# A change to a kernel

A Trainium2 kernel in Tile for eight cores. Each change is traced through the code before it is run; then its result is given, and at the end why.

## The inputs

From the reference program:

~~~python
D_MODEL = 1024
BATCH = 1
SEQ = 512
DEPTH = 1
HEAD_DIM = 64
MOBA_HEADS = D_MODEL // (2 * HEAD_DIM)
DIFF_HEADS = D_MODEL // (4 * HEAD_DIM)
MOBA_WIDTH = MOBA_HEADS * HEAD_DIM
DIFF_QK_WIDTH = DIFF_HEADS * 2 * HEAD_DIM
DIFF_V_DIM = 2 * HEAD_DIM
DIFF_WIDTH = DIFF_HEADS * DIFF_V_DIM
MIX_WIDTH = MOBA_WIDTH + DIFF_WIDTH
IN_PROJ_WIDTH = 3 * MOBA_WIDTH + 2 * DIFF_QK_WIDTH + DIFF_WIDTH
MOBA_BLOCK = 256
MOBA_TOPK = 3
MOBA_QCHUNK = 32
DENSE_QBLOCK = 128
FFN_HIDDEN = ((8 * D_MODEL + 3 * 256 - 1) // (3 * 256)) * 256
ROPE_THETA = 10000.0
RMS_EPS = 1e-6
kernel_name = "hymba_moba_diffattn_swiglu"
_drawn_inputs = setup_float32
def setup_float32(seed: int = 0) -> dict:
    key = jax.random.key(0)
    ks = jax.random.split(key, 17)
    f32 = jnp.float32
    def nrm(k, shape, scale):
        return jax.random.normal(k, shape, f32) * scale
    def gain(k, shape):
        return 1.0 + 0.02 * jax.random.normal(k, shape, f32)
    L = DEPTH
    return {
        "x": jax.random.normal(ks[0], (BATCH, SEQ, D_MODEL), f32),
        "attn_norm": gain(ks[1], (L, D_MODEL)),
        "w_in": nrm(ks[2], (L, D_MODEL, IN_PROJ_WIDTH), D_MODEL ** -0.5),
        "moba_q_norm": gain(ks[3], (L, HEAD_DIM)),
        "moba_k_norm": gain(ks[4], (L, HEAD_DIM)),
        "diff_q_norm": gain(ks[5], (L, HEAD_DIM)),
        "diff_k_norm": gain(ks[6], (L, HEAD_DIM)),
        "lambda_q1": nrm(ks[7], (L, HEAD_DIM), 0.1),
        "lambda_k1": nrm(ks[8], (L, HEAD_DIM), 0.1),
        "lambda_q2": nrm(ks[9], (L, HEAD_DIM), 0.1),
        "lambda_k2": nrm(ks[10], (L, HEAD_DIM), 0.1),
        "diff_subln": gain(ks[11], (L, DIFF_V_DIM)),
        "w_out": nrm(ks[12], (L, MIX_WIDTH, D_MODEL), MIX_WIDTH ** -0.5),
        "ffn_norm": gain(ks[13], (L, D_MODEL)),
        "w_gate": nrm(ks[14], (L, D_MODEL, FFN_HIDDEN), D_MODEL ** -0.5),
        "w_up": nrm(ks[15], (L, D_MODEL, FFN_HIDDEN), D_MODEL ** -0.5),
        "w_down": nrm(ks[16], (L, FFN_HIDDEN, D_MODEL), FFN_HIDDEN ** -0.5),
    }
def setup_float32(seed=0):
    import zlib
    import numpy as np
    out = dict(_drawn_inputs(seed))
    spreads = {}
    factors = {'attn_norm': 2.757,
     'moba_q_norm': 8.0,
     'moba_k_norm': 8.0,
     'diff_q_norm': 4.857,
     'diff_k_norm': 4.754,
     'lambda_k1': 2.926,
     'lambda_q2': 7.528,
     'lambda_k2': 8.0,
     'diff_subln': 4.741,
     'ffn_norm': 4.152}
    for name, (base, spread) in spreads.items():
        noise = np.random.default_rng([zlib.crc32(name.encode()), seed]).standard_normal(out[name].shape)
        drawn = base * np.exp(spread * noise) if base else spread * noise
        out[name] = __import__('jax').numpy.asarray(drawn.astype(out[name].dtype))
    for name, factor in factors.items():
        out[name] = (out[name] * factor).astype(out[name].dtype)
    return out
def setup_inputs():
    return {k: jnp.asarray(v).astype(jnp.bfloat16) for k, v in setup_float32(0).items()}
~~~

## The kernel

This version passes the check below.

~~~python
import math
import ml_dtypes
import numpy as np
import concourse.bass as bass
from concourse import mybir
BF = mybir.dt.bfloat16
F16 = mybir.dt.float16
F32 = mybir.dt.float32
ACT = mybir.ActivationFunctionType
ALU = mybir.AluOpType
AX = mybir.AxisListType
P = 128
EPS = 1e-6
GROUPS = [list(range(8))]
HALF = 1408
CHUNKS = [(0, 512), (512, 512), (1024, 384)]
def input_shard_spec():
    return {
        "w_gate": (None, None, "hbm"),
        "w_up": (None, None, "hbm"),
        "w_down": (None, "hbm", None),
    }
def _tables():
    pos = np.arange(512, dtype=np.float64)
    inv = 1.0 / (10000.0 ** (np.arange(0, 64, 2) / 64.0))
    ang = inv[:, None] * pos[None, :]
    cos = np.tile(np.cos(ang), (4, 1))
    sin = np.tile(np.sin(ang), (4, 1))
    t16 = np.concatenate([cos[:, :256], sin[:, :256], cos[:, 256:], sin[:, 256:]], axis=1).astype(np.float16)
    perm = np.zeros((P, P))
    for b in range(2):
        for i in range(32):
            perm[b * 64 + 32 + i, b * 64 + i] = -1.0
            perm[b * 64 + i, b * 64 + 32 + i] = 1.0
    ones = np.ones((P, P))
    blk = np.zeros((P, P))
    blk[:64, :64] = 1.0 / 64
    blk[64:, 64:] = 1.0 / 64
    i = np.arange(P)
    mq = np.where(i[None, :] > i[:, None], -1e30, 0.0)
    tb = np.concatenate([ones, blk, perm, mq], axis=1).astype(ml_dtypes.bfloat16)
    return t16, tb, np.eye(P).astype(ml_dtypes.bfloat16)
class _Plan:
    LAT = {"pe": 0.2, "act": 0.15, "dve": 0.14, "pool": 0.15, "dma": 0.0}
    def __init__(self, banks):
        self.ops, self.banks = {}, banks
    def add(self, name, eng, deps, fn, alloc=None, uses=(), extra=0.0):
        self.ops[name] = dict(eng=eng if isinstance(eng, dict) else {eng[0]: eng[1]}, deps=list(deps), fn=fn,
                              alloc=alloc, uses=([alloc] if alloc else []) + list(uses), extra=extra)
    def arrive(self, name, t):
        self.ops[name] = dict(at=t, deps=[])
    def run(self):
        ops, tail = self.ops, {}
        order = list(ops)
        succ = {n: [] for n in order}
        for n in order:
            for d in ops[n]["deps"]:
                succ[d].append(n)
        def path(n):
            if n not in tail:
                o = ops[n]
                own = 0.0 if "at" in o else min(o["eng"].values()) + 0.15 + o["extra"]
                tail[n] = own + max([path(s) for s in succ[n]], default=0.0)
            return tail[n]
        users = {}
        for n in order:
            for b in ops[n].get("uses", ()):
                users.setdefault(b, []).append(n)
        done = {n: (ops[n]["at"], "dma") for n in order if "at" in ops[n]}
        free, allocs = {}, []
        left = [n for n in order if n not in done]
        while left:
            best = None
            for n in left:
                o = ops[n]
                if any(d not in done for d in o["deps"]):
                    continue
                slot = 0.0
                if o["alloc"] and len(allocs) >= self.banks:
                    old = users[allocs[len(allocs) - self.banks]]
                    if any(u not in done for u in old):
                        continue
                    slot = max(done[u][0] for u in old) + 0.15
                for e, dur in o["eng"].items():
                    t = max([slot, free.get(e, 0.0)] + [
                        done[d][0] + (0.0 if done[d][1] == e == "pe" else self.LAT[done[d][1]]) for d in o["deps"]])
                    key = (t if len(o["eng"]) == 1 else t + dur - min(o["eng"].values()))
                    cand = (key - 0.12 * path(n), n, e, t, dur)
                    if best is None or cand[0] < best[0]:
                        best = cand
            assert best is not None, left
            _, n, e, t, dur = best
            o = ops[n]
            if o["alloc"]:
                allocs.append(o["alloc"])
            o["fn"](e)
            done[n] = (t + dur, e)
            free[e] = t + dur
            left.remove(n)
def _after(tc, inst, *deps):
    for d in deps:
        tc.add_manual_dep(
            inst.ins, d.ins.name,
            mybir.DependencyInfo(mybir.DependencyClass.Sync, mybir.DependencyReason.DATA), reason="order of loads")
def kernel(tc, ins, outs):
    nc = tc.nc
    with tc.manual_schedule():
        _body(tc, nc, ins, outs)
def _body(tc, nc, ins, outs):
    x = ins["x"][0]
    out = outs[0][0]
    t16_np, tb_np, id_np = _tables()
    t16_d = nc.inline_tensor(t16_np, name="t16")
    tb_d = nc.inline_tensor(tb_np, name="tb")
    id_d = nc.inline_tensor(id_np, name="idt")
    with (
        tc.sbuf_pool(name="wts", bufs=1) as wp,
        tc.sbuf_pool(name="acts", bufs=1) as ap_,
        tc.sbuf_pool(name="work", bufs=3) as wk,
        tc.psum_pool(name="ps", bufs=8) as pp,
    ):
        def bank(name, dt=F32):
            return pp.tile([P, 2048 // (4 if dt == F32 else 2)], dt, name=name, tag="bank")
        idt = wp.tile([P, P], BF, name="idt")
        nc.scalar.dma_start(out=idt[:], in_=id_d[:, :])
        ident = idt[:]
        va = wp.tile([8, P], BF, name="va")
        nc.gpsimd.dma_start(out=va[:], in_=ins["attn_norm"][0].rearrange("(k p) -> k p", p=P))
        nc.scalar.preload_act_table_set("natural_log_exp_and_others")
        dummy = wp.tile([P, 512], BF, name="dummy")
        nc.vector.memset(dummy[:], 0.0)
        xt = [ap_.tile([P, 1024], BF, name=f"x{t}") for t in range(4)]
        def load_x(t):
            nc.sync.dma_start(out=xt[t][:], in_=x[t * P:(t + 1) * P, :])
        load_x(0)
        load_x(1)
        pid = nc.sync.partition_id()
        off64 = nc.sync.snap(pid * 64)
        off128 = nc.sync.snap((pid // 2) * 128)
        w3 = ins["w_in"][0].rearrange("(k p) e -> p k e", p=P)
        wraw = wp.tile([P, 8, 448], BF, name="wraw")
        def load_w(dst, seg):
            nc.sync.dma_start(out=wraw[:, :, dst:dst + 64], in_=w3[:, :, seg * 512:(seg + 1) * 512][:, :, bass.ds(off64, 64)])
        t16 = wp.tile([P, 2, 2, 256], F16, name="t16")
        tb = wp.tile([P, 4, P], BF, name="tb")
        load_w(0, 0)
        load_w(64, 3)
        vq = wp.tile([2, P], BF, name="vq")
        nc.gpsimd.dma_start(out=vq[0:1, 0:64], in_=ins["moba_q_norm"][0:1, :])
        nc.gpsimd.dma_start(out=vq[0:1, 64:128], in_=ins["diff_q_norm"][0:1, :])
        nc.gpsimd.dma_start(out=vq[1:2, 0:64], in_=ins["moba_k_norm"][0:1, :])
        nc.gpsimd.dma_start(out=vq[1:2, 64:128], in_=ins["diff_k_norm"][0:1, :])
        load_w(128, 1)
        load_w(192, 4)
        nc.sync.dma_start(out=t16[:, 0], in_=t16_d[:, 0:512].rearrange("p (a b) -> p a b", a=2))
        nc.sync.dma_start(out=tb[:].rearrange("p a b -> p (a b)"), in_=tb_d[:, :])
        load_x(2)
        load_x(3)
        load_w(256, 2)
        nc.sync.dma_start(out=wraw[:, :, 320:448], in_=w3[:, :, 2560:3072][:, :, bass.ds(off128, 128)])
        nc.sync.dma_start(out=t16[:, 1], in_=t16_d[:, 512:1024].rearrange("p (a b) -> p a b", a=2))
        ones, blk, perm, mq = (tb[:, i, :] for i in range(4))
        vb = wp.tile([9, P], BF, name="vb")
        lv = wp.tile([P, 4, 64], BF, name="lv")
        xr = ap_.tile([P, 1024], BF, name="xr")
        nc.sync.dma_start(out=vb[0:8, :], in_=ins["ffn_norm"][0].rearrange("(k p) -> k p", p=P))
        nc.sync.dma_start(out=vb[8:9, :], in_=ins["diff_subln"][0:1, :])
        for i, nm in enumerate(("lambda_q1", "lambda_k1", "lambda_q2", "lambda_k2")):
            nc.sync.dma_start(out=lv[:, i, :], in_=ins[nm][0:1, :].broadcast_to([P, 64]))
        nc.sync.dma_start(out=xr[:], in_=x[bass.ds(off128, P), :])
        wo = wp.tile([P, 8, 1024], BF, name="wo")
        wo_d = ins["w_out"][0].rearrange("(k p) e -> p k e", p=P)
        for k in (4, 0):
            nc.sync.dma_start(out=wo[:, k:k + 4, :], in_=wo_d[:, k:k + 4, :])
        vm = ap_.tile([P, 4, 64], BF, name="vm")
        vd = ap_.tile([P, 4, 128], BF, name="vd")
        qz = [ap_.tile([P, 512], F16, name=f"qz{m}") for m in range(2)]
        nc.gpsimd.memset(qz[0][64:128, :], 0.0)
        nc.gpsimd.memset(qz[1][0:64, :], 0.0)
        mh = wp.tile([P, 4], F32, name="mh")
        nc.vector.memset(mh[:], -0.5)
        pw = bank("pw")
        for i in range(5):
            nc.tensor.matmul(pw[:], lhsT=dummy[:, 0:P], rhs=dummy[:], start=True, stop=True)
        plan = _Plan(8)
        add = plan.add
        B = {}
        for nm, t in (("x0", 2.8), ("x1", 3.8), ("wq", 5.3), ("wk", 6.8), ("t16a", 7.1), ("tb", 7.5), ("x2", 8.3),
                      ("x3", 9.1), ("wv", 11.3), ("t16b", 11.7), ("va", 3.0), ("vq", 4.8), ("vb", 12.0), ("lv", 13.0)):
            plan.arrive(nm, t)
        def E(e):
            return nc.vector if e == "dve" else nc.gpsimd
        def scaled(e, dst, src, s):
            if e == "act":
                return nc.scalar.activation(dst, src, ACT.Copy, scale=s)
            return nc.vector.tensor_scalar(out=dst, in0=src, scalar1=s, scalar2=None, op0=ALU.mult)
        def take(name, dt=F32):
            B[name] = bank(name.split(".")[0], dt)
            return B[name]
        ga = wp.tile([P, 8], F32, name="ga")
        add("vaT", ("pe", 0.05), ["va"], lambda e: nc.tensor.transpose(take("pv", BF)[:, 0:8], va[:], ident[0:8, 0:8]), alloc="pv")
        add("ga", ("dve", 0.07), ["vaT"], lambda e: nc.vector.tensor_scalar(
            out=ga[:], in0=B["pv"][:, 0:8], scalar1=1.0 / 16, scalar2=None, op0=ALU.mult), uses=["pv"])
        gb = wp.tile([P, 2], F32, name="gb")
        def f_gb(e):
            nc.vector.tensor_scalar(out=gb[:, 0:1], in0=B["pgb"][:, 0:1], scalar1=0.125, scalar2=None, op0=ALU.mult)
            nc.vector.tensor_copy(gb[:, 1:2], B["pgb"][:, 1:2])
        add("vqT", ("pe", 0.05), ["vq"], lambda e: nc.tensor.transpose(take("pgb", BF)[:, 0:2], vq[:], ident[0:2, 0:2]), alloc="pgb")
        add("gb", ("dve", 0.14), ["vqT"], f_gb, uses=["pgb"])
        gf = wp.tile([P, 9], F32, name="gf")
        def f_gf(e):
            nc.vector.tensor_copy(gf[:, 0:8], B["pgf"][:, 0:8])
            nc.vector.tensor_scalar(out=gf[:, 8:9], in0=B["pgf"][:, 8:9], scalar1=0.8, scalar2=None, op0=ALU.mult)
        add("vbT", ("pe", 0.05), ["vb"], lambda e: nc.tensor.transpose(take("pgf", BF)[:, 0:9], vb[:], ident[0:9, 0:9]), alloc="pgf")
        add("gf", ("dve", 0.14), ["vbT"], f_gf, uses=["pgf"])
        gsub = gf[:, 8:9]
        xT = ap_.tile([P, 8, 512], F16, name="xT")
        ss = ap_.tile([P, 4], F32, name="ss")
        mse = ap_.tile([P, 4], F32, name="mse")
        rs = ap_.tile([P, 4], F32, name="rs")
        epsd = ap_.tile([P, 4, P], BF, name="epsd")
        def f_ssq(t):
            def f(e):
                sq = wk.tile([P, 1024], BF, name="sqx")
                if e == "act":
                    nc.scalar.activation(sq[:], xt[t][:], ACT.Square, accum_out=ss[:, t:t + 1])
                else:
                    nc.vector.scalar_tensor_tensor(out=sq[:], in0=xt[t][:], scalar=1.0, in1=xt[t][:], op0=ALU.mult, op1=ALU.mult, accum_out=ss[:, t:t + 1])
            return f
        def f_xp(h, j, t):
            def f(e):
                if t == 0:
                    take(f"pt.{h}{j}", BF)
                for i in range(2):
                    k = 2 * j + i
                    nc.tensor.transpose(
                        B[f"pt.{h}{j}"][:, i * 512 + t * P:i * 512 + (t + 1) * P], xt[2 * h + t][:, k * P:(k + 1) * P], ident)
            return f
        def f_xe(h, j):
            def f(e):
                for i in range(2):
                    k = 2 * j + i
                    scaled(e, xT[:, k, h * 256:(h + 1) * 256], B[f"pt.{h}{j}"][:, i * 512:i * 512 + 256], ga[:, k:k + 1])
            return f
        def f_mse(t):
            return lambda e: nc.vector.tensor_scalar(
                out=mse[:, t:t + 1], in0=ss[:, t:t + 1], scalar1=1.0 / (1024 * 256), scalar2=EPS / 256, op0=ALU.mult, op1=ALU.add)
        def f_epsd(t):
            return lambda e: E(e).tensor_scalar(out=epsd[:, t, :], in0=ident, scalar1=mse[:, t:t + 1], scalar2=EPS, op0=ALU.mult, op1=ALU.mult)
        def f_rs(t):
            return lambda e: nc.gpsimd.tensor_tensor(out=rs[:, t:t + 1], in0=mse[:, t:t + 1], in1=mh[:, 0:1], op=ALU.pow)
        for t in range(4):
            add(f"ssq{t}", {"act": 1.04, "dve": 1.14}, [f"x{t}"], f_ssq(t))
            add(f"mse{t}", ("dve", 0.07), [f"ssq{t}"], f_mse(t))
            add(f"epsd{t}", ("pool", 0.25), [f"mse{t}"], f_epsd(t))
            add(f"rs{t}", ("pool", 0.5), [f"mse{t}"], f_rs(t))
        for h in range(2):
            for j in range(4):
                b = f"pt.{h}{j}"
                add(f"xp{h}{j}0", ("pe", 0.13), [f"x{2 * h}"], f_xp(h, j, 0), alloc=b)
                add(f"xp{h}{j}1", ("pe", 0.13), [f"x{2 * h + 1}", f"xp{h}{j}0"], f_xp(h, j, 1), uses=[b])
                add(f"xe{h}{j}", {"dve": 0.52, "act": 0.72}, [f"xp{h}{j}1", "ga"], f_xe(h, j), uses=[b])
        kT = ap_.tile([P, 512], F16, name="kT")
        T = {}
        def f_proj(n, h):
            lo = {"q": 0, "k": 128}[n]
            def f(e):
                pq = take(f"pq.{n}{h}")
                for k in range(8):
                    nc.tensor.matmul(pq[:, 0:256], lhsT=wraw[:, k, lo:lo + P], rhs=xT[:, k, h * 256:(h + 1) * 256], start=(k == 0), stop=(k == 7))
            return f
        def f_cp(n, h):
            def f(e):
                T["g", n, h] = wk.tile([P, 256], F16, name="qg", bufs=4)
                g = gb[:, 0:1] if n == "q" else gb[:, 1:2]
                nc.scalar.activation(T["g", n, h][:], B[f"pq.{n}{h}"][:, 0:256], ACT.Copy, scale=g)
            return f
        def f_sq(n, h):
            def f(e):
                T["s", n, h] = wk.tile([P, 256], BF, name="sqq", bufs=4)
                nc.scalar.activation(T["s", n, h][:], B[f"pq.{n}{h}"][:, 0:256], ACT.Square)
            return f
        def f_rot(n, h, i):
            def f(e):
                T[i, n, h] = wk.tile([P, 256], F16, name=f"rot{i}", bufs=4)
                E(e).tensor_tensor(out=T[i, n, h][:], in0=T["g", n, h][:], in1=t16[:, h, i, :], op=ALU.mult)
            return f
        def f_pe1(n, h):
            def f(e):
                pm = take(f"pm.{n}{h}")
                nc.tensor.matmul(pm[:, 0:256], lhsT=ones, rhs=epsd[:, 2 * h:2 * h + 2, :].rearrange("p a b -> p (a b)"), start=True, stop=False)
                nc.tensor.matmul(pm[:, 0:256], lhsT=blk, rhs=T["s", n, h][:], start=False, stop=True)
            return f
        def f_pe2(n, h):
            def f(e):
                pr = take(f"pr.{n}{h}")
                nc.tensor.matmul(pr[:, 0:256], lhsT=ident, rhs=T[0, n, h][:], start=True, stop=False)
                nc.tensor.matmul(pr[:, 0:256], lhsT=perm, rhs=T[1, n, h][:], start=False, stop=True)
            return f
        def f_ln(n, h):
            def f(e):
                T["r", n, h] = wk.tile([P, 256], F32, name="rq", bufs=4)
                nc.scalar.activation(T["r", n, h][:], B[f"pm.{n}{h}"][:, 0:256], ACT.Ln)
            return f
        def f_ex(n, h):
            return lambda e: nc.scalar.activation(T["r", n, h][:], T["r", n, h][:], ACT.Exp, scale=-0.5)
        def f_out(n, h, p0, m, d):
            return lambda e: nc.vector.tensor_tensor(
                out=d[p0:p0 + m, h * 256:(h + 1) * 256], in0=B[f"pr.{n}{h}"][p0:p0 + m, 0:256], in1=T["r", n, h][p0:p0 + m, :], op=ALU.mult)
        for h in range(2):
            for n in "qk":
                b, c, d = f"pq.{n}{h}", f"pm.{n}{h}", f"pr.{n}{h}"
                add(f"proj{n}{h}", ("pe", 1.0), ["w" + n] + [f"xe{h}{j}" for j in range(4)], f_proj(n, h), alloc=b)
                add(f"cp{n}{h}", ("act", 0.26), [f"proj{n}{h}", "gb"], f_cp(n, h), uses=[b])
                add(f"sq{n}{h}", ("act", 0.26), [f"proj{n}{h}"], f_sq(n, h), uses=[b])
                for i in range(2):
                    add(f"rot{i}{n}{h}", {"dve": 0.2, "pool": 0.55}, [f"cp{n}{h}", "t16a" if h == 0 else "t16b"], f_rot(n, h, i))
                add(f"pe1{n}{h}", ("pe", 0.22), [f"sq{n}{h}", f"epsd{2 * h}", f"epsd{2 * h + 1}", "tb"], f_pe1(n, h), alloc=c)
                add(f"pe2{n}{h}", ("pe", 0.22), [f"rot0{n}{h}", f"rot1{n}{h}", "tb"], f_pe2(n, h), alloc=d)
                add(f"ln{n}{h}", ("act", 0.26), [f"pe1{n}{h}"], f_ln(n, h), uses=[c])
                add(f"ex{n}{h}", ("act", 0.31), [f"ln{n}{h}"], f_ex(n, h))
                if n == "q":
                    add(f"out1q{h}", ("dve", 0.33), [f"ex{n}{h}", f"pe2{n}{h}"], f_out(n, h, 64, 64, qz[1]), uses=[d])
                    add(f"out0q{h}", ("dve", 0.33), [f"ex{n}{h}", f"pe2{n}{h}"], f_out(n, h, 0, 64, qz[0]), uses=[d])
                else:
                    add(f"outk{h}", ("dve", 0.33), [f"ex{n}{h}", f"pe2{n}{h}"], f_out(n, h, 0, P, kT), uses=[d])
        def f_v(t):
            def f(e):
                pv_ = take(f"pvv.{t}")
                for k in range(8):
                    nc.tensor.matmul(pv_[:, 0:192], lhsT=xT[:, k, t * P:(t + 1) * P], rhs=wraw[:, k, 256:448], start=(k == 0), stop=(k == 7))
            return f
        def f_ve(t):
            def f(e):
                scaled(e, vd[:, t, :], B[f"pvv.{t}"][:, 64:192], rs[:, t:t + 1])
                scaled(e, vm[:, t, :], B[f"pvv.{t}"][:, 0:64], rs[:, t:t + 1])
            return f
        for t in range(4):
            add(f"v{t}", ("pe", 0.7), ["wv"] + [f"xe{t // 2}{j}" for j in range(4)], f_v(t), alloc=f"pvv.{t}")
            add(f"ve{t}", {"act": 0.45, "dve": 0.45}, [f"v{t}", f"rs{t}"], f_ve(t), uses=[f"pvv.{t}"])
        so = [ap_.tile([P, 8, 64], BF, name="som"), ap_.tile([P, 8, 128], BF, name="sod")]
        ro = [ap_.tile([P, 8, 64], BF, name="rom"), ap_.tile([P, 8, 128], BF, name="rod")]
        VT, DV = [vm, vd], [64, 128]
        last = {}
        def f_S(m, t):
            def f(e):
                w = (t + 1) * P
                s = take(f"s.{m}{t}")
                nc.tensor.matmul(s[:, 0:w], lhsT=qz[m][:, t * P:w], rhs=kT[:, 0:w], start=True, stop=False)
                nc.tensor.matmul(s[:, t * P:w], lhsT=ident, rhs=mq, start=False, stop=True)
            return f
        def f_M(m, t):
            def f(e):
                w = (t + 1) * P
                T["nm", m, t] = wk.tile([P, 1], F32, name="nm", bufs=8)
                nc.vector.tensor_reduce(out=T["nm", m, t][:], in_=B[f"s.{m}{t}"][:, 0:w], axis=AX.X, op=ALU.max, negate=True)
            return f
        def f_E(m, t):
            def f(e):
                w = (t + 1) * P
                T["p", m, t] = wk.tile([P, 512], BF, name="pb", bufs=8)
                T["sm", m, t] = wk.tile([P, 1], F32, name="sm", bufs=8)
                nc.scalar.activation(T["p", m, t][:, 0:w], B[f"s.{m}{t}"][:, 0:w], ACT.Exp, bias=T["nm", m, t][:], accum_out=T["sm", m, t][:])
            return f
        def f_T(m, t):
            def f(e):
                pt = take(f"ptp.{m}{t}", BF)
                for k in range(t + 1):
                    nc.tensor.transpose(pt[:, k * P:(k + 1) * P], T["p", m, t][:, k * P:(k + 1) * P], ident)
            return f
        def f_C(m, t):
            def f(e):
                w = (t + 1) * P
                T["pT", m, t] = wk.tile([P, 512], BF, name="pT", bufs=8)
                src = B[f"ptp.{m}{t}"][:, 0:w]
                if e == "act":
                    nc.scalar.copy(T["pT", m, t][:, 0:w], src)
                else:
                    nc.vector.tensor_copy(T["pT", m, t][:, 0:w], src)
            return f
        def f_R(m, t):
            def f(e):
                T["rc", m, t] = wk.tile([P, 1], F32, name="rc", bufs=8)
                nc.vector.reciprocal(T["rc", m, t][:], T["sm", m, t][:])
            return f
        def f_V(m, t):
            def f(e):
                po = take(f"po.{m}{t}")
                for k in range(t + 1):
                    nc.tensor.matmul(po[:, 0:DV[m]], lhsT=T["pT", m, t][:, k * P:(k + 1) * P], rhs=VT[m][:, k, :], start=(k == 0), stop=(k == t))
            return f
        def f_O(m, t):
            def f(e):
                dv = DV[m]
                last.setdefault(m, []).append(scaled(
                    e, so[m][:, 2 * t:2 * t + 2, :], B[f"po.{m}{t}"][:, 0:dv].unsqueeze(1).broadcast_to([P, 2, dv]), T["rc", m, t][:]))
            return f
        for m in (1, 0):
            for t in range(4):
                w = (t + 1) * P
                n = f"{m}{t}"
                hs = range(t // 2 + 1)
                first = 5.0 if m else 0.0
                add("S" + n, ("pe", 0.06 + w / 2200), [f"out{m}q{t // 2}"] + [f"outk{h}" for h in hs], f_S(m, t), alloc="s." + n)
                add("M" + n, ("dve", 0.07 + w / 960), ["S" + n], f_M(m, t), uses=["s." + n])
                add("E" + n, ("act", 0.24 + w / 1200), ["M" + n], f_E(m, t), uses=["s." + n])
                add("T" + n, ("pe", 0.06 * (t + 1)), ["E" + n], f_T(m, t), alloc="ptp." + n)
                add("C" + n, {"dve": 0.07 + w / 1920, "act": 0.15 + w / 1200}, ["T" + n], f_C(m, t), uses=["ptp." + n])
                add("R" + n, ("dve", 0.08), ["E" + n], f_R(m, t))
                add("V" + n, ("pe", 0.06 * (t + 1)), ["C" + n] + [f"ve{k}" for k in range(t + 1)], f_V(m, t), alloc="po." + n)
                add("O" + n, {"act": 0.36 if m else 0.25, "dve": 0.4 if m else 0.26}, ["V" + n, "R" + n], f_O(m, t), uses=["po." + n], extra=first)
        def a2a(m):
            with tc.collective(replica_groups=GROUPS, shared_outs=[ro[m][:]], sems=1) as cc:
                inc = cc.remote_dma_broadcast_einops(ro[m][:], so[m][:], remote_sem=cc.sems[0], rearrange="R p S f -> S p R f")
                cc.wait_inc(cc.sems[0], inc, acquire=[ro[m][:]])
        add("a2a1", ("pool", 2.4), [f"O1{t}" for t in range(4)], lambda e: a2a(1))
        add("a2a0", ("pool", 2.4), [f"O0{t}" for t in range(4)], lambda e: a2a(0))
        lp = ap_.tile([P, 2, 64], F32, name="lp")
        ls = ap_.tile([P, 2], F32, name="ls")
        le = ap_.tile([P, 2], F32, name="le")
        nlam = ap_.tile([P, 1], F32, name="nlam")
        lam0 = 0.8 - 0.6 * math.exp(0.0)
        add("lam0", ("pool", 0.4), ["lv"], lambda e: nc.gpsimd.tensor_tensor(out=lp[:], in0=lv[:, 0:4:2, :], in1=lv[:, 1:4:2, :], op=ALU.mult))
        add("lam1", ("dve", 0.2), ["lam0"], lambda e: nc.vector.tensor_reduce(out=ls[:], in_=lp[:], axis=AX.X, op=ALU.add))
        add("lam2", ("act", 0.1), ["lam1"], lambda e: nc.scalar.activation(le[:], ls[:], ACT.Exp))
        add("lam3", ("pool", 0.2), ["lam2"], lambda e: nc.gpsimd.tensor_tensor(out=nlam[:], in0=le[:, 1:2], in1=le[:, 0:1], op=ALU.subtract))
        add("lam4", ("pool", 0.2), ["lam3"], lambda e: nc.gpsimd.tensor_scalar(out=nlam[:], in0=nlam[:], scalar1=-lam0, scalar2=None, op0=ALU.add))
        plan.run()
        wg = wp.tile([P, 8, HALF], BF, name="wg")
        wu = wp.tile([P, 8, HALF], BF, name="wu")
        wg_d = ins["w_gate"][0].rearrange("(k p) e -> p k e", p=P)
        wu_d = ins["w_up"][0].rearrange("(k p) e -> p k e", p=P)
        wd = wp.tile([P, 11, 1024], BF, name="wd")
        wd_d = ins["w_down"][0].rearrange("(k p) e -> p k e", p=P)
        held = [(wz, d, k, lo, n) for lo, n in CHUNKS for wz, d in ((wg, wg_d), (wu, wu_d)) for k in (0, 4)]
        for i, (wz, wz_d, k, lo, n) in enumerate(held):
            ld = nc.sync.dma_start(out=wz[:, k:k + 4, lo:lo + n], in_=wz_d[:, k:k + 4, lo:lo + n])
            _after(tc, ld, *last[1 if i < 1 else 0])
        for k, n in ((0, 4), (4, 4), (8, 3)):
            nc.sync.dma_start(out=wd[:, k:k + n, :], in_=wd_d[:, k:k + n, :])
        mT = ap_.tile([P, 8, P], BF, name="mT")
        rod, rom = ro[1], ro[0]
        cb = ap_.tile([P, 4, P], F32, name="cb")
        nc.vector.scalar_tensor_tensor(out=cb[:], in0=rod[:, 1:8:2, :], scalar=nlam[:], in1=rod[:, 0:8:2, :], op0=ALU.mult, op1=ALU.add)
        dss = ap_.tile([P, 4], F32, name="dss")
        for j in range(4):
            jk = wk.tile([P, P], F32, name="jk")
            if j % 2:
                nc.scalar.activation(jk[:], cb[:, j, :], ACT.Square, accum_out=dss[:, j:j + 1])
            else:
                nc.vector.scalar_tensor_tensor(out=jk[:], in0=cb[:, j, :], scalar=1.0, in1=cb[:, j, :], op0=ALU.mult, op1=ALU.mult, accum_out=dss[:, j:j + 1])
        drs = ap_.tile([P, 4], F32, name="drs")
        nc.vector.tensor_scalar(out=drs[:], in0=dss[:], scalar1=1.0 / 128, scalar2=EPS, op0=ALU.mult, op1=ALU.add)
        nc.scalar.activation(drs[:], drs[:], ACT.Ln)
        nc.scalar.activation(drs[:], drs[:], ACT.Exp, scale=-0.5)
        nc.scalar.preload_act_table_set("silu_and_others")
        dn = ap_.tile([P, 4, P], BF, name="dn")
        nc.vector.tensor_tensor(out=dn[:], in0=cb[:], in1=drs[:].unsqueeze(2).broadcast_to([P, 4, P]), op=ALU.mult)
        pt = bank("ptd", BF)
        for j in range(4):
            nc.tensor.transpose(pt[:, j * P:(j + 1) * P], dn[:, j, :], ident)
        nc.vector.tensor_scalar(out=mT[:, 4:8, :], in0=pt[:, 0:512].rearrange("p (a b) -> p a b", a=4), scalar1=gsub, scalar2=None, op0=ALU.mult)
        pos = [bank("po0"), bank("po1")]
        def oproj(n, ks, start, stop):
            for k in ks:
                nc.tensor.matmul(pos[n][:], lhsT=mT[:, k, :], rhs=wo[:, k, n * 512:(n + 1) * 512], start=start and k == ks[0], stop=stop and k == ks[-1])
        oproj(0, (4, 5, 6, 7), True, False)
        oproj(1, (4, 5, 6, 7), True, False)
        pt = bank("ptm", BF)
        for e in range(4):
            nc.tensor.transpose(pt[:, e * P:(e + 1) * P], rom[:, 2 * e:2 * e + 2, :].rearrange("p a b -> p (a b)"), ident)
        nc.vector.tensor_copy(mT[:, 0:4, :], pt[:, 0:512].rearrange("p (a b) -> p a b", a=4))
        oproj(0, (0, 1, 2, 3), False, True)
        oproj(1, (0, 1, 2, 3), False, True)
        x2 = ap_.tile([P, 1024], BF, name="x2")
        hT = ap_.tile([P, 8, P], BF, name="hT")
        def x2add(lo, n):
            nc.vector.tensor_tensor(out=x2[:, lo:lo + n], in0=pos[lo // 512][:, lo % 512:lo % 512 + n], in1=xr[:, lo:lo + n], op=ALU.add)
        def h2T(k0, n, eng):
            pt = bank("pth", BF)
            for k in range(n):
                nc.tensor.transpose(pt[:, k * P:(k + 1) * P], x2[:, (k0 + k) * P:(k0 + k + 1) * P], ident)
            if eng == "dve":
                nc.vector.tensor_tensor(
                    out=hT[:, k0:k0 + n, :], in0=pt[:, 0:n * P].rearrange("p (a b) -> p a b", a=n),
                    in1=gf[:, k0:k0 + n].unsqueeze(2).broadcast_to([P, n, P]), op=ALU.mult)
            else:
                for k in range(n):
                    nc.scalar.activation(hT[:, k0 + k, :], pt[:, k * P:(k + 1) * P], ACT.Copy, scale=gf[:, k0 + k:k0 + k + 1])
        x2add(0, 512)
        h2T(0, 4, "act")
        x2add(512, 256)
        x2add(768, 256)
        h2T(4, 2, "dve")
        h2T(6, 2, "dve")
        ss2 = ap_.tile([P, 1], F32, name="ss2")
        sq = wk.tile([P, 1024], BF, name="sqx")
        nc.scalar.activation(sq[:], x2[:], ACT.Square, accum_out=ss2[:])
        r2 = ap_.tile([P, 1], F32, name="r2")
        nc.vector.tensor_scalar(out=r2[:], in0=ss2[:], scalar1=1.0 / 1024, scalar2=EPS, op0=ALU.mult, op1=ALU.add)
        nc.gpsimd.tensor_tensor(out=r2[:], in0=r2[:], in1=mh[:, 0:1], op=ALU.pow)
        aT = ap_.tile([P, 11, P], BF, name="aT")
        gu = {}
        def gate_up(c, ks, which=(0, 1)):
            lo, n = CHUNKS[c]
            for i in which:
                if (c, i) not in gu:
                    gu[c, i] = bank("pgu")
                for k in ks:
                    nc.tensor.matmul(gu[c, i][:, 0:n], lhsT=hT[:, k, :], rhs=(wg, wu)[i][:, k, lo:lo + n], start=(k == 0), stop=(k == 7))
        aas = {}
        def act(c):
            lo, n = CHUNKS[c]
            sg = wk.tile([P, 512], BF, name="sg")
            nc.scalar.activation(sg[:, 0:n], gu[c, 0][:, 0:n], ACT.Silu, scale=r2[:])
            aas[c] = wk.tile([P, 512], BF, name="aa")
            nc.vector.scalar_tensor_tensor(out=aas[c][:, 0:n], in0=gu[c, 1][:, 0:n], scalar=r2[:], in1=sg[:, 0:n], op0=ALU.mult, op1=ALU.mult)
        def actT(c):
            lo, n = CHUNKS[c]
            pt = bank("pta", BF)
            for i in range(n // P):
                nc.tensor.transpose(pt[:, i * P:(i + 1) * P], aas[c][:, i * P:(i + 1) * P], ident)
            nc.vector.tensor_copy(aT[:, lo // P:(lo + n) // P, :], pt[:, 0:n].rearrange("p (a b) -> p a b", b=P))
        gate_up(0, range(0, 4))
        gate_up(0, range(4, 8))
        act(0)
        gate_up(1, range(8))
        actT(0)
        act(1)
        gate_up(2, range(8))
        actT(1)
        act(2)
        y = ap_.tile([P, 1024], BF, name="y")
        pd = [bank("pd0"), bank("pd1")]
        def down(n, fs):
            for f in fs:
                nc.tensor.matmul(pd[n][:], lhsT=aT[:, f, :], rhs=wd[:, f, n * 512:(n + 1) * 512], start=(f == 0), stop=(f == 10))
        ya = [ap_.tile([P, 8, 512], BF, name=f"ya{n}") for n in range(2)]
        yo = [ap_.tile([P, 4, 512], BF, name=f"yo{n}") for n in range(2)]
        def finish(n):
            nc.vector.scalar_tensor_tensor(out=y[:, n * 512:(n + 1) * 512], in0=x2[:, n * 512:(n + 1) * 512], scalar=0.5, in1=pd[n][:], op0=ALU.mult, op1=ALU.add)
            with tc.collective(replica_groups=GROUPS, shared_outs=[ya[n][:]], sems=1) as cc:
                inc = cc.remote_dma_broadcast_einops(ya[n][:], y[:, n * 512:(n + 1) * 512], remote_sem=cc.sems[0], repeat="R p f -> S p R f")
                cc.wait_inc(cc.sems[0], inc, acquire=[ya[n][:]])
        def store(n):
            for t in range(0, 4, 2):
                nc.vector.tensor_tensor(out=yo[n][:, t:t + 2, :], in0=ya[n][:, 2 * t:2 * t + 4:2, :], in1=ya[n][:, 2 * t + 1:2 * t + 4:2, :], op=ALU.add)
                nc.sync.dma_start(
                    out=out[t * P:(t + 2) * P, n * 512:(n + 1) * 512].rearrange("(a p) f -> p a f", p=P), in_=yo[n][:, t:t + 2, :])
        down(0, range(0, 8))
        actT(2)
        down(0, range(8, 11))
        finish(0)
        down(1, range(0, 11))
        finish(1)
        store(0)
        store(1)
~~~

## The check

Each version is built for the chip and then run in the instruction-level simulator with its race detector on. The run must end, and the outputs must be finite and agree with the reference within bounds. A version can fail by a data race, a semaphore race, a deadlock, NaN or inf, wrong values, a read of memory that it has not written, or a refusal by the build. The simulator fills memory that was never written with NaN and refuses most reads of bytes that still belong to an earlier tile. Tile gives a tile its slot at its first write; tiles of one tag take their slots in the order in which the code first writes them, while other ready work may be reordered; a deadlock over slots is found when the kernel is built.

## Change 1, to the kernel above

~~~diff
--- before.py
+++ after.py
@@ -3,6 +3,8 @@
 import numpy as np
 import concourse.bass as bass
 from concourse import mybir
+from concourse.kernels.custom_comms.operand import get_peer_info
+from concourse.libnrt import ArmIdentity
 BF = mybir.dt.bfloat16
 F16 = mybir.dt.float16
 F32 = mybir.dt.float32
@@ -41,7 +43,7 @@
     tb = np.concatenate([ones, blk, perm, mq], axis=1).astype(ml_dtypes.bfloat16)
     return t16, tb, np.eye(P).astype(ml_dtypes.bfloat16)
 class _Plan:
-    LAT = {"pe": 0.2, "act": 0.15, "dve": 0.14, "pool": 0.15, "dma": 0.0}
+    LAT = {"pe": 0.2, "act": 0.15, "dve": 0.14, "pool": 0.15, "dma": 0.0, "net": 0.0}
     def __init__(self, banks):
         self.ops, self.banks = {}, banks
     def add(self, name, eng, deps, fn, alloc=None, uses=(), extra=0.0):
@@ -182,6 +184,9 @@
         pw = bank("pw")
         for i in range(5):
             nc.tensor.matmul(pw[:], lhsT=dummy[:, 0:P], rhs=dummy[:], start=True, stop=True)
+        PIECES = [(0, 512), (512, 256), (768, 256)]
+        ya = [ap_.tile([P, 8, n], BF, name=f"ya{i}") for i, (lo, n) in enumerate(PIECES)]
+        yo = [ap_.tile([P, 4, n], BF, name=f"yo{i}") for i, (lo, n) in enumerate(PIECES)]
         plan = _Plan(8)
         add = plan.add
         B = {}
@@ -413,8 +418,9 @@
             with tc.collective(replica_groups=GROUPS, shared_outs=[ro[m][:]], sems=1) as cc:
                 inc = cc.remote_dma_broadcast_einops(ro[m][:], so[m][:], remote_sem=cc.sems[0], rearrange="R p S f -> S p R f")
                 cc.wait_inc(cc.sems[0], inc, acquire=[ro[m][:]])
-        add("a2a1", ("pool", 2.4), [f"O1{t}" for t in range(4)], lambda e: a2a(1))
-        add("a2a0", ("pool", 2.4), [f"O0{t}" for t in range(4)], lambda e: a2a(0))
+        for m in (1, 0):
+            add(f"a2a{m}", ("pool", 0.5), [f"O{m}{t}" for t in range(4)], lambda e, m=m: a2a(m))
+            add(f"got{m}", ("net", 1.9 if m else 1.6), [f"a2a{m}"], lambda e: None)
         lp = ap_.tile([P, 2, 64], F32, name="lp")
         ls = ap_.tile([P, 2], F32, name="ls")
         le = ap_.tile([P, 2], F32, name="le")
@@ -425,6 +431,113 @@
         add("lam2", ("act", 0.1), ["lam1"], lambda e: nc.scalar.activation(le[:], ls[:], ACT.Exp))
         add("lam3", ("pool", 0.2), ["lam2"], lambda e: nc.gpsimd.tensor_tensor(out=nlam[:], in0=le[:, 1:2], in1=le[:, 0:1], op=ALU.subtract))
         add("lam4", ("pool", 0.2), ["lam3"], lambda e: nc.gpsimd.tensor_scalar(out=nlam[:], in0=nlam[:], scalar1=-lam0, scalar2=None, op0=ALU.add))
+        mT = ap_.tile([P, 8, P], BF, name="mT")
+        rod, rom = ro[1], ro[0]
+        cb = ap_.tile([P, 4, P], F32, name="cb")
+        dss = ap_.tile([P, 4], F32, name="dss")
+        drs = ap_.tile([P, 4], F32, name="drs")
+        dn = ap_.tile([P, 4, P], BF, name="dn")
+        add("cb", ("dve", 0.66), ["got1", "lam4"], lambda e: nc.vector.scalar_tensor_tensor(
+            out=cb[:], in0=rod[:, 1:8:2, :], scalar=nlam[:], in1=rod[:, 0:8:2, :], op0=ALU.mult, op1=ALU.add))
+        def f_dsq(j):
+            def f(e):
+                jk = wk.tile([P, P], F32, name="jk", bufs=4)
+                if e == "act":
+                    nc.scalar.activation(jk[:], cb[:, j, :], ACT.Square, accum_out=dss[:, j:j + 1])
+                else:
+                    nc.vector.scalar_tensor_tensor(out=jk[:], in0=cb[:, j, :], scalar=1.0, in1=cb[:, j, :], op0=ALU.mult, op1=ALU.mult, accum_out=dss[:, j:j + 1])
+            return f
+        def f_drs(e):
+            nc.scalar.activation(drs[:], drs[:], ACT.Ln)
+            nc.scalar.activation(drs[:], drs[:], ACT.Exp, scale=-0.5)
+        def f_dT(e):
+            pt = take("ptd", BF)
+            for j in range(4):
+                nc.tensor.transpose(pt[:, j * P:(j + 1) * P], dn[:, j, :], ident)
+        def f_mT(e):
+            pt = take("ptm", BF)
+            for i in range(4):
+                nc.tensor.transpose(pt[:, i * P:(i + 1) * P], rom[:, 2 * i:2 * i + 2, :].rearrange("p a b -> p (a b)"), ident)
+        def f_mE(e):
+            src = B["ptm"][:, 0:512].rearrange("p (a b) -> p a b", a=4)
+            if e == "act":
+                nc.scalar.copy(mT[:, 0:4, :], src)
+            else:
+                nc.vector.tensor_copy(mT[:, 0:4, :], src)
+        for j in range(4):
+            add(f"dsq{j}", {"dve": 0.2, "act": 0.3}, ["cb"], f_dsq(j))
+            add(f"dn{j}", {"dve": 0.2, "act": 0.26}, ["drs"], lambda e, j=j: scaled(e, dn[:, j, :], cb[:, j, :], drs[:, j:j + 1]))
+        add("dmn", ("dve", 0.07), [f"dsq{j}" for j in range(4)], lambda e: nc.vector.tensor_scalar(
+            out=drs[:], in0=dss[:], scalar1=1.0 / 128, scalar2=EPS, op0=ALU.mult, op1=ALU.add))
+        add("drs", ("act", 0.34), ["dmn"], f_drs)
+        add("silu", ("act", 1.28), ["drs"], lambda e: nc.scalar.preload_act_table_set("silu_and_others"))
+        add("dT", ("pe", 0.26), [f"dn{j}" for j in range(4)], f_dT, alloc="ptd")
+        add("dE", {"dve": 0.4, "act": 0.58}, ["dT", "gf"], lambda e: scaled(
+            e, mT[:, 4:8, :], B["ptd"][:, 0:512].rearrange("p (a b) -> p a b", a=4), gsub), uses=["ptd"])
+        add("mT", ("pe", 0.26), ["got0"], f_mT, alloc="ptm")
+        add("mE", {"dve": 0.33, "act": 0.58}, ["mT"], f_mE, uses=["ptm"])
+        def f_warm(e):
+            nc.tensor.matmul(B["pw2"][:], lhsT=dummy[:, 0:P], rhs=dummy[:], start=True, stop=True)
+        add("warm", ("pe", 0.27), ["a2a0"], lambda e: (take("pw2"), f_warm(e)), alloc="pw2")
+        for i in range(8):
+            add(f"warm{i}", ("pe", 0.27), ["warm"], f_warm, uses=["pw2"])
+        started = {}
+        def f_op(n, lo):
+            def f(e):
+                if n not in started:
+                    take(f"po{n}")
+                first, started[n] = n not in started, started.get(n, 0) + 1
+                for k in range(lo, lo + 4):
+                    nc.tensor.matmul(B[f"po{n}"][:], lhsT=mT[:, k, :], rhs=wo[:, k, n * 512:(n + 1) * 512],
+                                     start=first and k == lo, stop=started[n] == 2 and k == lo + 3)
+            return f
+        for n in range(2):
+            add(f"opm{n}", ("pe", 1.06), ["mE"], f_op(n, 0), alloc=f"po{n}")
+            add(f"opd{n}", ("pe", 1.06), ["dE", f"opm{n}"], f_op(n, 4), uses=[f"po{n}"])
+        x2 = ap_.tile([P, 1024], BF, name="x2")
+        hT = ap_.tile([P, 8, P], BF, name="hT")
+        ss2 = ap_.tile([P, 2], F32, name="ss2")
+        r2 = ap_.tile([P, 1], F32, name="r2")
+        def f_xa(lo, n):
+            return lambda e: nc.vector.tensor_tensor(
+                out=x2[:, lo:lo + n], in0=B[f"po{lo // 512}"][:, lo % 512:lo % 512 + n], in1=xr[:, lo:lo + n], op=ALU.add)
+        def f_hT(k0, n):
+            def f(e):
+                pt = take(f"pth.{k0}", BF)
+                for k in range(n):
+                    nc.tensor.transpose(pt[:, k * P:(k + 1) * P], x2[:, (k0 + k) * P:(k0 + k + 1) * P], ident)
+            return f
+        def f_hE(k0, n):
+            def f(e):
+                pt = B[f"pth.{k0}"]
+                if e == "dve":
+                    nc.vector.tensor_tensor(
+                        out=hT[:, k0:k0 + n, :], in0=pt[:, 0:n * P].rearrange("p (a b) -> p a b", a=n),
+                        in1=gf[:, k0:k0 + n].unsqueeze(2).broadcast_to([P, n, P]), op=ALU.mult)
+                else:
+                    for k in range(n):
+                        nc.scalar.activation(hT[:, k0 + k, :], pt[:, k * P:(k + 1) * P], ACT.Copy, scale=gf[:, k0 + k:k0 + k + 1])
+            return f
+        def f_sq2(n):
+            def f(e):
+                sq = wk.tile([P, 512], BF, name="sq2", bufs=2)
+                nc.scalar.activation(sq[:], x2[:, n * 512:(n + 1) * 512], ACT.Square, accum_out=ss2[:, n:n + 1])
+            return f
+        def f_r2(e):
+            nc.vector.tensor_tensor(out=r2[:], in0=ss2[:, 0:1], in1=ss2[:, 1:2], op=ALU.add)
+            nc.vector.tensor_scalar(out=r2[:], in0=r2[:], scalar1=1.0 / 1024, scalar2=EPS, op0=ALU.mult, op1=ALU.add)
+        for lo, n in ((0, 512), (512, 256), (768, 256)):
+            k0, m = lo // P, n // P
+            add(f"xa{lo}", ("dve", 0.07 + n / 960), [f"opd{lo // 512}"], f_xa(lo, n), uses=[f"po{lo // 512}"])
+            add(f"hT{k0}", ("pe", 0.066 * m), [f"xa{lo}"], f_hT(k0, m), alloc=f"pth.{k0}")
+            add(f"hE{k0}", {"dve": 0.07 + n / 960, "act": 0.26 * m}, [f"hT{k0}", "gf"], f_hE(k0, m), uses=[f"pth.{k0}"], extra=6.0)
+        add("sq20", ("act", 0.55), ["xa0", "silu"], f_sq2(0))
+        add("sq21", ("act", 0.55), ["xa512", "xa768", "silu"], f_sq2(1))
+        add("r2a", ("dve", 0.25), ["sq20", "sq21"], f_r2)
+        add("r2", ("pool", 0.5), ["r2a"], lambda e: nc.gpsimd.tensor_tensor(out=r2[:], in0=r2[:], in1=mh[:, 0:1], op=ALU.pow))
+        for i, (lo, n) in enumerate(PIECES):
+            for c in range(0, 8, 2048 // n // 2):
+                add(f"clr{i}{c}", ("pool", 1.0), ["v1"], lambda e, i=i, c=c, n=n: nc.gpsimd.memset(ya[i][:, c:c + 1024 // n, :], 0.0))
         plan.run()
         wg = wp.tile([P, 8, HALF], BF, name="wg")
         wu = wp.tile([P, 8, HALF], BF, name="wu")
@@ -438,67 +551,6 @@
             _after(tc, ld, *last[1 if i < 1 else 0])
         for k, n in ((0, 4), (4, 4), (8, 3)):
             nc.sync.dma_start(out=wd[:, k:k + n, :], in_=wd_d[:, k:k + n, :])
-        mT = ap_.tile([P, 8, P], BF, name="mT")
-        rod, rom = ro[1], ro[0]
-        cb = ap_.tile([P, 4, P], F32, name="cb")
-        nc.vector.scalar_tensor_tensor(out=cb[:], in0=rod[:, 1:8:2, :], scalar=nlam[:], in1=rod[:, 0:8:2, :], op0=ALU.mult, op1=ALU.add)
-        dss = ap_.tile([P, 4], F32, name="dss")
-        for j in range(4):
-            jk = wk.tile([P, P], F32, name="jk")
-            if j % 2:
-                nc.scalar.activation(jk[:], cb[:, j, :], ACT.Square, accum_out=dss[:, j:j + 1])
-            else:
-                nc.vector.scalar_tensor_tensor(out=jk[:], in0=cb[:, j, :], scalar=1.0, in1=cb[:, j, :], op0=ALU.mult, op1=ALU.mult, accum_out=dss[:, j:j + 1])
-        drs = ap_.tile([P, 4], F32, name="drs")
-        nc.vector.tensor_scalar(out=drs[:], in0=dss[:], scalar1=1.0 / 128, scalar2=EPS, op0=ALU.mult, op1=ALU.add)
-        nc.scalar.activation(drs[:], drs[:], ACT.Ln)
-        nc.scalar.activation(drs[:], drs[:], ACT.Exp, scale=-0.5)
-        nc.scalar.preload_act_table_set("silu_and_others")
-        dn = ap_.tile([P, 4, P], BF, name="dn")
-        nc.vector.tensor_tensor(out=dn[:], in0=cb[:], in1=drs[:].unsqueeze(2).broadcast_to([P, 4, P]), op=ALU.mult)
-        pt = bank("ptd", BF)
-        for j in range(4):
-            nc.tensor.transpose(pt[:, j * P:(j + 1) * P], dn[:, j, :], ident)
-        nc.vector.tensor_scalar(out=mT[:, 4:8, :], in0=pt[:, 0:512].rearrange("p (a b) -> p a b", a=4), scalar1=gsub, scalar2=None, op0=ALU.mult)
-        pos = [bank("po0"), bank("po1")]
-        def oproj(n, ks, start, stop):
-            for k in ks:
-                nc.tensor.matmul(pos[n][:], lhsT=mT[:, k, :], rhs=wo[:, k, n * 512:(n + 1) * 512], start=start and k == ks[0], stop=stop and k == ks[-1])
-        oproj(0, (4, 5, 6, 7), True, False)
-        oproj(1, (4, 5, 6, 7), True, False)
-        pt = bank("ptm", BF)
-        for e in range(4):
-            nc.tensor.transpose(pt[:, e * P:(e + 1) * P], rom[:, 2 * e:2 * e + 2, :].rearrange("p a b -> p (a b)"), ident)
-        nc.vector.tensor_copy(mT[:, 0:4, :], pt[:, 0:512].rearrange("p (a b) -> p a b", a=4))
-        oproj(0, (0, 1, 2, 3), False, True)
-        oproj(1, (0, 1, 2, 3), False, True)
-        x2 = ap_.tile([P, 1024], BF, name="x2")
-        hT = ap_.tile([P, 8, P], BF, name="hT")
-        def x2add(lo, n):
-            nc.vector.tensor_tensor(out=x2[:, lo:lo + n], in0=pos[lo // 512][:, lo % 512:lo % 512 + n], in1=xr[:, lo:lo + n], op=ALU.add)
-        def h2T(k0, n, eng):
-            pt = bank("pth", BF)
-            for k in range(n):
-                nc.tensor.transpose(pt[:, k * P:(k + 1) * P], x2[:, (k0 + k) * P:(k0 + k + 1) * P], ident)
-            if eng == "dve":
-                nc.vector.tensor_tensor(
-                    out=hT[:, k0:k0 + n, :], in0=pt[:, 0:n * P].rearrange("p (a b) -> p a b", a=n),
-                    in1=gf[:, k0:k0 + n].unsqueeze(2).broadcast_to([P, n, P]), op=ALU.mult)
-            else:
-                for k in range(n):
-                    nc.scalar.activation(hT[:, k0 + k, :], pt[:, k * P:(k + 1) * P], ACT.Copy, scale=gf[:, k0 + k:k0 + k + 1])
-        x2add(0, 512)
-        h2T(0, 4, "act")
-        x2add(512, 256)
-        x2add(768, 256)
-        h2T(4, 2, "dve")
-        h2T(6, 2, "dve")
-        ss2 = ap_.tile([P, 1], F32, name="ss2")
-        sq = wk.tile([P, 1024], BF, name="sqx")
-        nc.scalar.activation(sq[:], x2[:], ACT.Square, accum_out=ss2[:])
-        r2 = ap_.tile([P, 1], F32, name="r2")
-        nc.vector.tensor_scalar(out=r2[:], in0=ss2[:], scalar1=1.0 / 1024, scalar2=EPS, op0=ALU.mult, op1=ALU.add)
-        nc.gpsimd.tensor_tensor(out=r2[:], in0=r2[:], in1=mh[:, 0:1], op=ALU.pow)
         aT = ap_.tile([P, 11, P], BF, name="aT")
         gu = {}
         def gate_up(c, ks, which=(0, 1)):
@@ -531,27 +583,42 @@
         actT(1)
         act(2)
         y = ap_.tile([P, 1024], BF, name="y")
-        pd = [bank("pd0"), bank("pd1")]
-        def down(n, fs):
+        pd = {}
+        def down(i, fs):
+            lo, n = PIECES[i]
+            if i not in pd:
+                pd[i] = bank("pd")
             for f in fs:
-                nc.tensor.matmul(pd[n][:], lhsT=aT[:, f, :], rhs=wd[:, f, n * 512:(n + 1) * 512], start=(f == 0), stop=(f == 10))
-        ya = [ap_.tile([P, 8, 512], BF, name=f"ya{n}") for n in range(2)]
-        yo = [ap_.tile([P, 4, 512], BF, name=f"yo{n}") for n in range(2)]
-        def finish(n):
-            nc.vector.scalar_tensor_tensor(out=y[:, n * 512:(n + 1) * 512], in0=x2[:, n * 512:(n + 1) * 512], scalar=0.5, in1=pd[n][:], op0=ALU.mult, op1=ALU.add)
-            with tc.collective(replica_groups=GROUPS, shared_outs=[ya[n][:]], sems=1) as cc:
-                inc = cc.remote_dma_broadcast_einops(ya[n][:], y[:, n * 512:(n + 1) * 512], remote_sem=cc.sems[0], repeat="R p f -> S p R f")
-                cc.wait_inc(cc.sems[0], inc, acquire=[ya[n][:]])
-        def store(n):
-            for t in range(0, 4, 2):
-                nc.vector.tensor_tensor(out=yo[n][:, t:t + 2, :], in0=ya[n][:, 2 * t:2 * t + 4:2, :], in1=ya[n][:, 2 * t + 1:2 * t + 4:2, :], op=ALU.add)
-                nc.sync.dma_start(
-                    out=out[t * P:(t + 2) * P, n * 512:(n + 1) * 512].rearrange("(a p) f -> p a f", p=P), in_=yo[n][:, t:t + 2, :])
+                nc.tensor.matmul(pd[i][:, 0:n], lhsT=aT[:, f, :], rhs=wd[:, f, lo:lo + n], start=(f == 0), stop=(f == 10))
+        def y_piece(i):
+            lo, n = PIECES[i]
+            nc.vector.scalar_tensor_tensor(
+                out=y[:, lo:lo + n], in0=x2[:, lo:lo + n], scalar=0.5, in1=pd[i][:, 0:n], op0=ALU.mult, op1=ALU.add)
         down(0, range(0, 8))
         actT(2)
         down(0, range(8, 11))
-        finish(0)
+        y_piece(0)
         down(1, range(0, 11))
-        finish(1)
-        store(0)
-        store(1)
+        y_piece(1)
+        down(2, range(0, 11))
+        y_piece(2)
+        arms = [ArmIdentity(k, n=128) for k in range(128)]
+        place = {a.logical: a.pa for a in arms}
+        with tc.collective(replica_groups=GROUPS, shared_outs=[t[:] for t in ya], sems=len(PIECES)) as cc:
+            for arm in tc.SwitchCoreId(engines=[mybir.EngineType.Pool], n=128):
+                rank = arm.logical % 8
+                root = place[arm.logical - rank]
+                if rank:
+                    to = get_peer_info(arm.pa, root)
+                    for i, (lo, n) in enumerate(PIECES):
+                        cc.remote_dma(ya[i][:, rank, :], y[:, lo:lo + n], remote_sem=cc.sems[i],
+                                      pid=to.peer_pid, routing_id=to.peer_routing_id, dma_engine_mask=to.peer_dma_mask)
+                else:
+                    total = sum(get_peer_info(place[arm.logical + r], root).peer_dma_mask.bit_count() for r in range(1, 8))
+                    cc.wait_entry_barrier(synchronizes=[t[:] for t in ya])
+                    for i in range(len(PIECES)):
+                        cc.wait_inc(cc.sems[i], total, acquire=[ya[i][:]])
+        for i, (lo, n) in enumerate(PIECES):
+            nc.vector.tensor_tensor(out=yo[i][:, 1:4, :], in0=ya[i][:, 2:8:2, :], in1=ya[i][:, 3:8:2, :], op=ALU.add)
+            nc.vector.tensor_tensor(out=yo[i][:, 0, :], in0=y[:, lo:lo + n], in1=ya[i][:, 1, :], op=ALU.add)
+            nc.sync.dma_start(out=out[:, lo:lo + n].rearrange("(a p) f -> p a f", p=P), in_=yo[i][:])
~~~

### Trace

1. Hunks in order.
- Two imports, `get_peer_info` and `ArmIdentity`, and a "net" latency in `LAT`.
- `PIECES` of 512, 256 and 256 columns, with `ya` and `yo` allocated per piece.
- Each `a2a` becomes a 0.5 Pool op plus a fictitious `got{m}` on "net".
- The middle of the kernel (`cb` to `r2`) moves into the plan, with new tags "jk" (bufs=4) and "sq2" (bufs=2), banks `ptd`, `ptm`, `pw2`, `po0`, `po1`, `pth.*`, and memsets of `ya`.
- The old straight-line middle is removed.
- `down` runs per piece, and two all-to-all broadcasts become one collective with three semaphores in which ranks 1 to 7 send to rank 0.

2. Do the "net" ops disturb the plan? `got1` has `fn` returning None, and `done["got1"]` gets engine "net". The lookup `self.LAT[done[d][1]]` finds 0.0. `cb` depends on `got1` and `lam4`, so it is emitted after `a2a(1)`. The real order comes from `acquire=[ro[m][:]]` in `wait_inc`, which precedes the read of `rod` in program order. The durations are only estimates.

3. Late-bound names, since every function runs in `plan.run()`. `lambda e, m=m: a2a(m)` binds m. `f_op(n, lo)`, `f_xa(lo, n)`, `f_hT(k0, n)`, `f_hE` and `f_sq2` take parameters. `clr` binds i, c and n. The `dn{j}` lambda binds j. The reuse of `n`, `m` and `lo` as loop variables therefore reaches none of them.

4. Accumulation in `po0`. `opd0` lists `opm0` as a dependency, so `opm0` runs first: `n not in started` is true, the tuple's right side is computed before the store, `first` is True and `started[0]` is 1. It takes the bank and writes k=0..3, with start at k=0 and no stop. `opd0` has `first` False and `started[0]`=2, runs k=4..7 and stops at k=7. Other groups use other banks, so the Trainium skill's warning about `first_mm` clearing a whole bank's bits does not bite here.

5. Bank slots. The plan refuses an allocation until all users of the one eight earlier are done. `pw` sits ahead of the plan and takes one slot, so plan allocation 7 reuses `pw`, whose five matmuls precede everything. Allocation 8 comes only after all users of allocation 0 are done, so a bank is free for it. `pw2` lists `warm` and `warm0..7` as users, so a late `warm7` blocks a reuse instead of following it. Could all candidates be blocked? `warm*` needs only `a2a0`, so it always becomes ready; `po0` is freed through `opd0` and `xa0`, whose chain allocates `ptd` and `ptm` first. The live set there is `pw2`, `ptd`, `ptm`, `po0`, `po1` and the three `pth` banks, and `ptd` and `ptm` are done before the first `pth` is taken, so it stays under eight.

6. Banks after the plan. First writes are pgu×4, pta, pgu×2, pta, pd0, pta, pd1, pd2, which is indices 0 to 11. pd0 (8), pd1 (10) and pd2 (11) take banks freed by readers in `act(0)`, `actT(0)` or `act(1)`. All these readers are issued earlier and do not depend on the new writer.

7. Work tiles. "jk" has four uses over four buffers, "sq2" two over two. "sqx" loses its last use, leaving four over three, each freed as its own Square ends. No tile is read after its slot could be recycled.

8. Values in the moved part. `dmn` waits for all four `dsq`, then `drs` runs Ln and Exp in place, and `dn{j}` scales by column j. `f_r2` adds the two halves of `ss2`, divides by 1024 and adds EPS; Pool then applies pow −0.5 from `mh`. The sums equal the old one over 1024 columns. Same-engine chains such as the two DVE ops on `r2` need a wait, as the Trainium skill notes for read-after-write on that engine; Tile tracks that dependency through the tile.

9. Activation tables. `silu` follows `drs`. `lam2` (Exp) lies upstream of `cb`, hence upstream of `silu`. Could an `E0t` Exp be emitted after `silu`? No dependency forbids it. The Trainium skill says a back-end pass places a load before every activation that needs one, so this costs time and not values.

10. Coverage of the memsets. For n=512 the step is 2048//512//2 = 2 with width 1024//512 = 2: c = 0, 2, 4, 6. For n=256 the step is 4 with width 4: c = 0, 4. All eight slots of every `ya` are written on every core, so a non-root core, which receives nothing, reads zeros and not unwritten bytes.

11. Can the root's memset race a peer's write? The memsets are on the root's own Pool queue before the collective, and `shared_outs=[t[:] for t in ya]` names the same tiles. The root calls `cc.wait_entry_barrier(synchronizes=...)`; the senders make no explicit call. Whether `cc.remote_dma` waits for the peer's readiness is in an unseen body, so the printed lines leave that open; naming the buffers as shared outputs is the line that points to an order.

12. Semaphore counts. Each sem i receives one transfer from each of seven ranks. The root waits once per sem for `total`, the sum of the seven `peer_dma_mask.bit_count()`. There is only a final wait, so no prefix of increments can meet it if each masked engine posts one, which agrees with the Trainium skill's account that each participating engine's last descriptor is a +1. The hand-made count bypasses any returned increment; whether the sequencer tops it up to 16 on this path is not printed. Nothing on the page contradicts the count.

13. Deadlock across cores? In the printed arms ranks 1 to 7 send; the root only waits. Both earlier exchanges send before waiting on every core. No cycle is seen.

14. The root's sum. For t from 1 to 3, slots 2t and 2t+1 carry the two halves of row block t, each with 0.5·x2. `yo[:,1:4]` is slots 2,4,6 plus 3,5,7, three each. `yo[:,0]` is own `y` plus slot 1. The store "(a p) f -> p a f" gives four blocks for each piece, and the pieces cover 0 to 1024. Correct on rank 0. `y` and `ya` both start at partition 0, so the DVE operands share a quadrant.

15. Other ranks write `out` too: block 0 is their own partial `y`, and blocks 1 to 3 are zeros. These are finite but wrong. If the check compares every core's `out`, the result is wrong values. Which core's output is compared is not printed. Zeroing `ya` makes those ranks' stores defined, and only rank 0 is built to hold the answer.

16. Space: `ya` and `yo` keep their total bytes, and the new tags add a few KiB. No concern.

17. Weighing. The plan's rewrite closes throughout. Remaining are the comparison of non-root outputs (wrong values), the hand-computed count (hang or semaphore race) and sender readiness (data race); none is shown to fail by a printed line. The riskiest new access is the root's DVE read of `ya`, closed by `cc.wait_inc(cc.sems[i], total, acquire=[ya[i][:]])`. The forecast is a pass, with wrong values on non-root cores as the main alternative.

Verdict before the run: it passes the check (chance of passing: 64 in 100).

### Result

The version passed the check.

## Why change 1 passed

A near version read memory that it had not written, or went out of bounds:

~~~text
concourse.bass_interp.WorkerFailure: Worker process crashed during simulation: 3 (exit code 1)
Worker 3 raised RuntimeError: Attempt to read data for sbuf tensor ya0_790 (id: 133) accessed memory that's uninitialized
~~~

From that version to this one:

~~~diff
--- before.py
+++ after.py
@@ -185,4 +185,7 @@
         for i in range(5):
             nc.tensor.matmul(pw[:], lhsT=dummy[:, 0:P], rhs=dummy[:], start=True, stop=True)
+        PIECES = [(0, 512), (512, 256), (768, 256)]
+        ya = [ap_.tile([P, 8, n], BF, name=f"ya{i}") for i, (lo, n) in enumerate(PIECES)]
+        yo = [ap_.tile([P, 4, n], BF, name=f"yo{i}") for i, (lo, n) in enumerate(PIECES)]
         plan = _Plan(8)
         add = plan.add
@@ -533,4 +536,7 @@
         add("r2a", ("dve", 0.25), ["sq20", "sq21"], f_r2)
         add("r2", ("pool", 0.5), ["r2a"], lambda e: nc.gpsimd.tensor_tensor(out=r2[:], in0=r2[:], in1=mh[:, 0:1], op=ALU.pow))
+        for i, (lo, n) in enumerate(PIECES):
+            for c in range(0, 8, 2048 // n // 2):
+                add(f"clr{i}{c}", ("pool", 1.0), ["v1"], lambda e, i=i, c=c, n=n: nc.gpsimd.memset(ya[i][:, c:c + 1024 // n, :], 0.0))
         plan.run()
         wg = wp.tile([P, 8, HALF], BF, name="wg")
@@ -585,7 +591,4 @@
             for f in fs:
                 nc.tensor.matmul(pd[i][:, 0:n], lhsT=aT[:, f, :], rhs=wd[:, f, lo:lo + n], start=(f == 0), stop=(f == 10))
-        PIECES = [(0, 512), (512, 256), (768, 256)]
-        ya = [ap_.tile([P, 8, n], BF, name=f"ya{i}") for i, (lo, n) in enumerate(PIECES)]
-        yo = [ap_.tile([P, 4, n], BF, name=f"yo{i}") for i, (lo, n) in enumerate(PIECES)]
         def y_piece(i):
             lo, n = PIECES[i]
~~~

The weak place is the last collective. Only the arms with `if rank:` push, and every push goes to `root`, so on the other seven cores nothing arrives in `ya`. Yet the closing loop stands after the switch and runs on every core: `in0=ya[i][:, 2:8:2, :]`, `in1=ya[i][:, 3:8:2, :]` and `ya[i][:, 1, :]`.

The near version shows what follows. Worker 3, likely a non-root core, stopped with `ya0_790` "accessed memory that's uninitialized". The lines that differ are the memsets: `nc.gpsimd.memset(ya[i][:, c:c + 1024 // n, :], 0.0)`. For n=512 they cover slots 0, 2, 4, 6 two at a time; for n=256 slots 0 and 4 four at a time, so all eight slots of each `ya` are written on every core. The allocations move above the plan so that the memsets can name them.

The rule, never-written bytes may not be read by vector adds like these, comes from the check's statement and the message. On the root, the memset must precede the peers' writes: `shared_outs=[t[:] for t in ya]` and `cc.wait_entry_barrier(synchronizes=[t[:] for t in ya])` name those tiles; the code that would order them is not printed, and the detector reported nothing. A settled fact of the tools covers the semaphores: the join pads arms that announce no count up to the largest.

On a chip. No chip run of this version is shown, and a pass in the simulator leaves that open.

The trace in hindsight. Step 10 decided it: it counted the memsets over all eight slots and named the unwritten bytes they prevent, which is the near version's failure.

Step 12's "The root waits once per sem" is false: `wait_inc` by default executes nothing; it announces `total`, and later accesses to `ya[i]` wait. Step 13's "the root only waits" fails likewise for `wait_inc`. Step 13 also left out the non-root arms, which announce no count; the join pads them. Step 1's "new tags" is false for "jk": the old code already used it with the pool's three buffers, and only its count of four is new. Step 5's "needs only `a2a0`" leaves out that `warm` also takes a bank, `pw2`, and so needs a free slot.

The result settles three open doubts in the simulator: the hand-made count in step 12, the senders' readiness in step 11, and the non-root outputs in step 15, which did not fail the check. Steps 11, 12 and 15 rested on unprinted code. Step 17 ranked the root's read riskiest, whereas the message names a read of `ya0` with no writer.

To carry over. When an all-to-all exchange is narrowed so that only one core receives, check that code after the switch, which still runs on every core, reads only bytes that some line wrote on that core.
